# A change to a kernel

A Trainium2 kernel in raw Bass. Each change is traced through the code before it is run; then its result is given, and at the end why.

## The inputs

From the reference program:

~~~python
D_MODEL = 1024
BATCH = 1
SEQ = 1024
DEPTH = 1
D_MIX = D_MODEL
A_HEADS = 8
A_HEAD_DIM = 64
D_A = A_HEADS * A_HEAD_DIM
B_GROUPS = 8
B_GROUP_DIM = 64
D_B = B_GROUPS * B_GROUP_DIM
D_IN = 2 * D_A + D_B
CHUNK = 128
N_EXPERTS = 64
TOP_K = 8
N_EXPERT_GROUPS = 8
TOPK_GROUPS = 4
D_EXPERT = 256
D_SHARED = 256
ROUTED_SCALE = 2.5
EXPERT_BLOCK = 128
EPS = 1e-6
kernel_name = "hybrid_sgu_fnet_moe_encoder"
_drawn_inputs = setup_inputs
def setup_inputs(seed: int = 0) -> dict:
    key = jax.random.key(seed)
    ks = jax.random.split(key, 22)
    f32 = jnp.float32
    L = DEPTH
    def nrm(k, shape, scale):
        return jax.random.normal(k, shape, f32) * scale
    return {
        "x": jax.random.normal(ks[0], (BATCH, SEQ, D_MODEL), f32),
        "norm1_g": 1.0 + nrm(ks[1], (L, D_MODEL), 0.01),
        "w_in": nrm(ks[2], (L, D_MODEL, D_IN), D_MODEL ** -0.5),
        "sgu_ln_g": 1.0 + nrm(ks[3], (L, D_A), 0.01),
        "sgu_ln_b": nrm(ks[4], (L, D_A), 0.02),
        "w_spatial": nrm(ks[5], (L, A_HEADS, CHUNK, CHUNK), CHUNK ** -0.5),
        "b_spatial": 1.0 + nrm(ks[6], (L, A_HEADS, CHUNK), 0.01),
        "out_norm_a_g": 1.0 + nrm(ks[7], (L, D_A), 0.01),
        "out_norm_b_g": 1.0 + nrm(ks[8], (L, D_B), 0.01),
        "w_out": nrm(ks[9], (L, D_MIX, D_MODEL), D_MIX ** -0.5),
        "norm2_g": 1.0 + nrm(ks[10], (L, D_MODEL), 0.01),
        "w_router": nrm(ks[11], (L, D_MODEL, N_EXPERTS), D_MODEL ** -0.5),
        "router_bias": nrm(ks[12], (L, N_EXPERTS), 0.01),
        "w_gate": nrm(ks[13], (L, N_EXPERTS, D_MODEL, D_EXPERT), D_MODEL ** -0.5),
        "w_up": nrm(ks[14], (L, N_EXPERTS, D_MODEL, D_EXPERT), D_MODEL ** -0.5),
        "w_down": nrm(ks[15], (L, N_EXPERTS, D_EXPERT, D_MODEL), D_EXPERT ** -0.5),
        "ws_gate": nrm(ks[16], (L, D_MODEL, D_SHARED), D_MODEL ** -0.5),
        "ws_up": nrm(ks[17], (L, D_MODEL, D_SHARED), D_MODEL ** -0.5),
        "ws_down": nrm(ks[18], (L, D_SHARED, D_MODEL), D_SHARED ** -0.5),
        "final_norm_g": 1.0 + nrm(ks[19], (D_MODEL,), 0.01),
    }
def setup_inputs(seed=0):
    import zlib
    import numpy as np
    out = dict(_drawn_inputs(seed))
    spreads = {}
    factors = {}
    for name, (base, spread) in spreads.items():
        noise = np.random.default_rng([zlib.crc32(name.encode()), seed]).standard_normal(out[name].shape)
        drawn = base * np.exp(spread * noise) if base else spread * noise
        out[name] = __import__('jax').numpy.asarray(drawn.astype(out[name].dtype))
    for name, factor in factors.items():
        out[name] = (out[name] * factor).astype(out[name].dtype)
    return out
~~~

## The kernel

This version passes the check below. Parts that the changes do not touch are left out, as marked.

~~~python
from contextlib import ExitStack
import concourse.bass as bass
from concourse import mybir
P = 128
D = 1024
S = 1024
NC = S // P
KD = D // P
DA = 512
NH = 8
HD = DA // NH
NE = 64
# ... lines 13 to 37 left out
U32 = mybir.dt.uint32
R8 = 0.5 ** 0.5
HALF = NC // 2
LOW, SELF = HD // 2 - 1, 2
ROW_ORDER = [0, 1, 7, 2, 6, 3, 5, 4]
ROWS_AFTER = [1, 3, 5, 7, 8]
def build(nc, x, g1, w_in, ln_g, ln_b, wsT, bsT, ga, gb, w_out, g2, w_router, rbias, wg, wu, wd,
          sg, su, sd, dft_pos, dft_ch, gf, out, hn_d, y_d):
    ctx = ExitStack()
    with ctx:
        top = [nc.sbuf_base]
        def place(name, shape, dt, at=None):
            size = 2 if dt in (BF16, F16) else 4
            n = size
            for s in shape[1:]:
                n *= s
            n = (n + 31) // 32 * 32
            if at is None:
                at = top[0]
                top[0] += n
            return nc.alloc_sbuf_tensor_at(name, shape, dt, offset=at)
        base0 = top[0] = (top[0] + 63) // 64 * 64
        KB = 1024
        X_AT = base0
        T_AT = X_AT + 32 * KB
        W_AT = T_AT + 32 * KB
        U_AT = W_AT + 48 * KB
        V_AT = U_AT + 16 * KB
        Z_AT = V_AT + 16 * KB
        S_AT = Z_AT + 16 * KB
        D_AT = S_AT + 8 * KB
        R_AT = D_AT + 8 * KB
        top[0] = R_AT + 12 * KB
        xh = place("xh", [P, NC, D], F32, X_AT)
        T = place("T", [P, KD, S], F32, T_AT)
        w_in_sb = place("w_in_sb", [P, KD, 3 * DA], F32, W_AT)
        w_in_high = place("w_in_high", [P, KD, 2 * DA], F32R, X_AT)
        w_in_rest = place("w_in_rest", [P, KD, 3 * DA], F32R, W_AT)
        x_ring = place("x_ring", [P, 2, D], F32, Z_AT)
        xt_rest = place("xt_rest", [P, 2, KD, P], F32R, Z_AT + 8 * KB)
        xt_high = place("xt_high", [P, 2, KD, P], F32R, D_AT)
        w_out_sb = place("w_out_sb", [P, KD, D], F32, W_AT)
        w_out_high = [place("w_out_high0", [P, 4, D], F32R, U_AT), place("w_out_high1", [P, 4, D], F32R, Z_AT)]
        w_out_rest = place("w_out_rest", [P, KD, D], F32R, W_AT)
        cat_high = place("cat_high", [P, 2, KD, P], F32R, V_AT)
        cat_rest = place("cat_rest", [P, 2, KD, P], F32R, V_AT + 8 * KB)
        U = place("U", [P, 8, 4, P], F32, W_AT + 32 * KB)
        sgu_w = place("sgu_w", [P, 2, KD, F], F32, W_AT + 32 * KB)
        sgu_high = place("sgu_high", [P, 2, KD, F], F32R, X_AT)
        sgu_rest = place("sgu_rest", [P, 2, KD, F], F32R, W_AT + 32 * KB)
        sd_high = place("sd_high", [P, KF, D], F32R, X_AT + 16 * KB)
        hq_high = place("hq_high", [P, 3, KF, P], F32R, X_AT + 24 * KB)
        hq_rest = place("hq_rest", [P, 3, KF, P], F32R, X_AT + 28 * KB)
        xq_high = place("xq_high", [P, 2, KD, P], F32R, Z_AT)
        xq_rest = place("xq_rest", [P, 2, KD, P], F32R, Z_AT + 8 * KB)
        u_sb = place("u_sb", [P, NC, DA], F32, U_AT)
        v_sb = place("v_sb", [P, NC, DA], F32, V_AT)
        ab = place("ab", [P, 2, 4, 512], F32, V_AT)
        yb = place("yb", [P, NC, DA], F32, V_AT)
        zT = place("zT", [P, 4, S], F32, Z_AT)
        rows = place("rows", [P, 2, D], F32, S_AT)
        dt = place("dt", [P, 2, 4, P], F32, S_AT)
        V = place("V", [P, 2, 4, 2, P], F32, S_AT)
        dpos = place("dpos", [P, 2, HALF + 1, P], F32, D_AT)
        swap = place("swap", [P, P], F32, D_AT + 5 * KB)
        sd_w = place("sd_w", [P, KF, D], F32, D_AT)
        sd_rest = place("sd_rest", [P, KF, D], F32R, D_AT)
        g1_row = place("g1_row", [P, D], F32, R_AT)
        lng_row = place("lng_row", [P, DA], F32, R_AT + 4 * KB)
        lnb_row = place("lnb_row", [P, DA], F32, R_AT + 6 * KB)
        ga_row = place("ga_row", [P, DA], F32, R_AT + 8 * KB)
        gb_row = place("gb_row", [P, DA], F32, R_AT + 10 * KB)
        pick = [place("pick0", [P, 2, TOPK, P], F16, R_AT), place("pick1", [P, 2, TOPK, P], F16, R_AT + 6 * KB + 256)]
        rt_a = place("rt_a", [P, NC, NE], F32, R_AT + 4 * KB)
        count8 = place("count8", [P, TAB, TOPK], F16, W_AT)
        new_mark = place("new_mark", [P, 2, TAB, TOPK], F16, W_AT + 2176)
        hs2 = place("hs2", [P, 2, F], F32, W_AT + 10624)
        hh2 = place("hh2", [P, 2, F], F32, W_AT + 10624 + 2 * KB)
        Xg_first = place("Xg_first", [P, GATED], F32, W_AT + 16 * KB)
        mark = place("mark", [P, 4, TOPK, TAB], F16, W_AT + 16 * KB + GATED * 4)
        count_row = place("count_row", [P, TAB], F16, R_AT + 10 * KB + 768)
        copy_row = place("copy_row", [P, TAB], F32, R_AT + 11 * KB + 320)
        token = place("token", [P, NC], F32, R_AT + 11 * KB + 896)
        raw_gu = place("raw_gu", [P, 2, 2, KD, F], F32, U_AT)
        raw_dn = place("raw_dn", [P, 2, KF, D], F32, Z_AT)
        w_gu = place("w_gu", [P, 2, 2, 2, KD, F], F32R, X_AT)
        w_dn = place("w_dn", [P, 2, 2, KF, D], F32R, W_AT)
        Xg = place("Xg", [P, TURN, GATED], F32, W_AT + 32 * KB)
        xTh = place("xTh", [P, KD, P], F32R, R_AT)
        ob = place("ob", [P, TURN, D], F32, S_AT)
        xTl = place("xTl", [P, KD, P], F32R, R_AT + 4 * KB)
        g2_row = place("g2_row", [P, D], F32)
        idx_all = place("idx_all", [P, TAB], I32, top[0] - 4 * KB)
        row_all = place("row_all", [P, TAB], I32, top[0] - 3 * KB)
        le = place("le", [P, 4, NE], F32, top[0] - 2 * KB)
        dch = place("dch", [P, 3, 2, P], F32)
        C_AT = top[0] - 3 * KB
        scores = place("scores", [P, NC, NE], F32, C_AT)
        mask = place("mask", [P, NC, NE], BF16, C_AT + 2 * KB)
        hs = place("hs", [P, F], F32, C_AT)
        hh = place("hh", [P, F], F32, C_AT + KB)
        hTh = place("hTh", [P, KF, P], F32R, C_AT + 2 * KB)
        wsp = place("wsp", [P, NH, P], F32)
        M_AT = top[0] - 4 * KB
        rt_b = place("rt_b", [P, NC, NE], F32, M_AT + KB)
        slot8 = place("slot8", [P, NC, TOPK], F32, M_AT)
        item_i = place("item_i", [P, NC, TOPK], I32, M_AT + 256)
        item8 = place("item8", [P, NC, TOPK], F16, M_AT + 512)
        place8 = place("place8", [P, NC, TOPK], F16, M_AT + 768)
        m8 = place("m8", [P, 2, NG, 8], F32, M_AT)
        geq = place("geq", [P, 2, NG, TOPG], F32, M_AT + 512)
        gs = place("gs", [P, NC, NG], F32, M_AT + 768)
        gtop = place("gtop", [P, NC, 8], F32, M_AT + 3 * KB)
        gidx = place("gidx", [P, NC, 8], U32, M_AT + 3 * KB + 256)
        key_t = place("key_t", [NE, 4, NE], F32, M_AT)
        multi = place("multi", [NE, P], BF16, M_AT + 3 * KB + 768)
        etop = place("etop", [P, NC, 8], F32, M_AT + 3 * KB + 512)
        junk = place("junk", [P, D], BF16)
        bsp = place("bsp", [P, NH], F32)
        ident = place("ident", [P, P], F32)
        wr_sb = place("wr_sb", [P, KD, NE], F32)
        hTl = place("hTl", [P, KF, P], F32R, top[0] - 2 * KB)
        rb_row = place("rb_row", [P, NE], F32)
# ... lines 161 to 190 left out
        gf_row = place("gf_row", [P, D], F32, R_AT + 8 * KB)
# ... lines 192 to 194 left out
        ob_rest = [place("ob_rest0", [P, D], F32R, X_AT + 12 * KB), place("ob_rest1", [P, D], F32R, S_AT + 12 * KB),
# ... lines 196 to 217 left out
        s_bf, s_v, s_va, s_vd, s_y, s_sqb, s_rb, s_yb, s_tb, s_tbe = (sem(n) for n in (
# ... lines 219 to 414 left out
        def _(pe):
# ... lines 416 to 433 left out
                pe.wait_ge(s_xth, c + 1)
                pe.wait_ge(s_xtl, c + 1)
                if c == 0:
                    for k in range(KD):
                        if k == 4:
                            turn_x(1)
                        pe.wait_ge(s_wih, k + 1)
                        pe.wait_ge(s_wil, k + 1)
                        for half in range(2):
                            mm = z_a_products(c, half, k)
                            if k == KD - 1:
                                mm.then_inc(s_za, 1)
                    return
                for half in range(2):
                    if c >= 2:
                        pe.wait_ge(s_ge, 2 * (c - 2) + half + 1)
                    for k in range(KD):
                        mm = z_a_products(c, half, k)
                    mm.then_inc(s_za, 1)
            def z_b(g):
                th, et = g // 4, g % 4
                if g == 0:
                    pe.wait_ge(s_wib, 32)
                if g < 4:
                    pe.wait_ge(s_ge, 2 * (NC - 2) + g + 1)
                else:
                    pe.wait_ge(s_ze, g - 3)
                for k in range(KD):
                    mm = pe.matmul(ps[2 + g % 4][:, :], w_in_sb[:, k, 2 * DA + et * P:2 * DA + (et + 1) * P],
                                   T[:, k, th * 512:(th + 1) * 512], start=(k == 0), stop=(k == KD - 1))
                mm.then_inc(s_zb, 1)
            pe.wait_ge(s_cst, 1)
            turn_x(0)
            for c in range(NC):
                if 1 <= c < NC - 1:
                    turn_x(c + 1)
                z_a(c)
            for g in range(4):
                z_b(g)
            free4 = (0, 1, 6, 7)
            pe.wait_ge(s_vp, 2 * NC)
            pe.wait_ge(s_small, 16 * 9)
            for h in range(NH):
                if h >= 4:
                    pe.wait_ge(s_ya, h - 3)
                pe.matmul(ps[free4[h % 4]][:, :], wsp[:, h, :], v_sb[:, :, h * HD:(h + 1) * HD],
                          start=True, stop=True).then_inc(s_sg, 1)
            for g in range(4, 8):
                z_b(g)
            pe.wait_ge(s_ya, NH)
            for c in range(NC):
                pe.wait_ge(s_yn, c + 1)
                if c >= 4:
                    pe.wait_ge(s_tae, c - 3)
                for k in range(4):
                    tr = pe.transpose(ps[free4[c % 4]][:, k * P:(k + 1) * P], u_sb[:, c, k * P:(k + 1) * P], ident[:, :])
                tr.then_inc(s_ta, 1)
            terms = {0: [(0, 0)], 4: [(1, 0)], 1: [(2, 0), (3, 2)], 2: [(4, 0), (5, 2)], 3: [(6, 0), (7, 1)]}
# ... lines 492 to 502 stand in the diff
                        mm = pe.matmul(bank[:, (pair % 2) * 256:(pair % 2 + 1) * 256], U[:, a, pair, :],
                                       dch[:, m, :, :], start=(n == 0), stop=(n == len(terms[s0]) - 1))
                mm.then_inc(s_v, 1)
            def posn(s0):
                pe.wait_ge(s_va, s0 + 1)
                pe.wait_ge(s_vd, s0 + 1)
                if s0 < 2:
                    pe.wait_ge(s_tae, NC)
                else:
                    pe.wait_ge(s_yb, ROWS_AFTER[s0 - 2])
                for ri in range(2):
                    mm = pe.matmul(ps[s0 % 2][:, :], dpos[:, ri, s0, :], V[:, s0 % 2, :, ri, :],
                                   start=(ri == 0), stop=(ri == 1))
                mm.then_inc(s_y, 1)
            def turn_b(n):
                s0 = ROW_ORDER[n]
                pe.wait_ge(s_yb, n + 1)
                if n == 0:
                    pe.wait_ge(s_mk, CONSTS)
                if n >= 2:
                    pe.wait_ge(s_tbe, n - 1)
                for k in range(4):
                    block_, to = yb[:, s0, k * P:(k + 1) * P], ps[6 + n % 2][:, k * P:(k + 1) * P]
                    if s0 <= HALF:
                        tr = pe.transpose(to, block_, ident[:, :])
                    else:
                        tr = pe.matmul(to, block_, swap[:, :], start=True, stop=True)
                tr.then_inc(s_tb, 1)
            for s0 in range(HALF + 3):
                if s0 <= HALF:
                    chan(s0)
                if 1 <= s0 <= HALF + 1:
                    posn(s0 - 1)
                if s0 >= 2:
                    for n in range(ROWS_AFTER[s0 - 3] if s0 > 2 else 0, ROWS_AFTER[s0 - 2]):
                        turn_b(n)
            def w_o(c):
                if c == 0:
                    pe.wait_ge(s_woh, KD)
                    pe.wait_ge(s_wol, KD)
                    pe.wait_ge(s_yb, NC)
                pe.wait_ge(s_ch, c + 1)
                pe.wait_ge(s_cl, c + 1)
                if c >= 2:
                    pe.wait_ge(s_hx, 2 * (c - 1))
                for half in range(2):
                    cols_ = slice(half * 512, (half + 1) * 512)
                    for k in range(KD):
                        high, rest = w_out_high[k // 4][:, k % 4, cols_], w_out_rest[:, k, cols_]
                        products = ((cat_high, high), (cat_high, rest), (cat_rest, high))
                        for n, (x_, w_) in enumerate(products):
                            mm = pe.matmul(ps[2 * (c % 2) + half][:, :], x_[:, c % 2, k, :], w_,
                                           start=(k == 0 and n == 0), stop=(k == KD - 1 and n == 2))
                mm.then_inc(s_wo, 1)
            def turn_hn(c):
                pe.wait_ge(s_hn, c + 1)
                if c >= 1:
                    pe.wait_ge(s_t3a, c)
# ... lines 561 to 701 left out
            def gate_up(i, e, at):
# ... lines 703 to 705 left out
                for k in range(KD):
                    for x_, part in ((xTh, 0), (xTh, 1), (xTl, 0)):
                        mm = pe.matmul(ps[3][:, :], x_[:, k, :], w_gu[:, bass.ds(at, 1), part, :, k, :],
                                       start=(k == 0 and part == 0 and x_ is xTh), stop=(k == KD - 1 and x_ is xTl))
                mm.then_inc(s_gu, 1)
            def down(i, e, at, first=False):
# ... lines 712 to 716 left out
                for half in range(2):
                    for k in range(KF):
                        for h_, part in ((hTh, 0), (hTh, 1), (hTl, 0)):
                            mm = pe.matmul(ps[6 + half][:, :], h_[:, k, :],
                                           w_dn[:, bass.ds(at, 1), part, k, half * 512:(half + 1) * 512],
                                           start=(k == 0 and part == 0 and h_ is hTh), stop=(k == KF - 1 and h_ is hTl))
# ... lines 723 to 748 left out
            def last_rows(c, items):
                banks = ((0, 4), (1, 2), (3, 5), (6, 7))[c % 4]
                for half, bank in enumerate(banks):
                    for u in items:
                        for part, ob_ in enumerate((ob_high[:, u, :], ob_rest[u])):
                            mm = pe.matmul(ps[bank][:, :], onehot[u][:, c * P:(c + 1) * P],
                                           ob_[:, half * 512:(half + 1) * 512], start=(u == 0 and part == 0),
                                           stop=(u == TURN - 1 and part == 1))
# ... lines 757 to 790 left out
        def _(act):
# ... lines 792 to 845 left out
            def high_w_out(k):
                if k == 0:
                    act.wait_ge(s_wo_in, 32)
                    act.wait_ge(s_ta, NC)
                    act.wait_ge(s_bf, BUTTERFLY)
# ... lines 851 to 880 left out
            def high_sgu(pieces):
# ... lines 882 to 884 left out
                for m in pieces:
                    part = slice(m % 2 * 4, m % 2 * 4 + 4)
                    act.activation(sgu_high[:, m // 2, part, :], sgu_w[:, m // 2, part, :], ACT.Copy).then_inc(s_sgh, 1)
# ... lines 888 to 1091 left out
        def _(dv):
            def norm_x(c):
# ... lines 1094 to 1098 left out
                dv.scalar_tensor_tensor(out=rows[:, c % 2, :], in0=x_ring[:, c % 2, :], scalar=rs[:, 0, c:c + 1],
                                        in1=g1_row[:, :], op0=ALU.mult, op1=ALU.mult).then_inc(s_xs, 1)
            def evac_x(c):
                dv.wait_ge(s_t1, c + 1)
                dv.tensor_copy(T[:, 4:8, c * P:(c + 1) * P], ps[1 if c % 2 == 0 else 7][:, :].rearrange(
                    "p (k t) -> p k t", k=4)).then_inc(s_t1d, 1)
            def norm_v(c):
                dv.wait_ge(s_ge, 2 * c + 2)
                dv.bn_stats(bst[:, c, :], v_sb[:, c, :]).then_inc(s_ln, 1)
                dv.wait_ge(s_ln, 3 * c + 1)
                dv.bn_aggr(bag[:, c, :], bst[:, c, :]).then_inc(s_ln, 1)
                dv.wait_ge(s_lr, c + 1)
                dv.tensor_scalar(v_sb[:, c, :], v_sb[:, c, :], bag[:, c, 0:1], vr[:, c:c + 1], ALU.subtract,
                                 ALU.mult).then_inc(s_ln, 1)
            def rest_x(c):
                dv.wait_ge(s_xth, c + 1)
                if c >= 2:
                    dv.wait_ge(s_za, 2 * (c - 1))
                dv.tensor_tensor(xt_rest[:, c % 2, :, :], T[:, :, c * P:(c + 1) * P],
                                 xt_high[:, c % 2, :, :].bitcast(F32), ALU.subtract).then_inc(s_xtl, 1)
            norm_x(0)
            for c in range(NC):
                evac_x(c)
                rest_x(c)
                if c == 0:
                    for k in range(KD):
                        if k == 2:
                            norm_x(1)
                        dv.wait_ge(s_wih, k + 1)
                        dv.tensor_tensor(w_in_rest[:, k, 0:2 * DA], w_in_sb[:, k, 0:2 * DA],
                                         w_in_high[:, k, :].bitcast(F32), ALU.subtract).then_inc(s_wil, 1)
                if c + 2 < NC:
                    norm_x(c + 2)
                if c >= 1:
                    norm_v(c - 1)
            norm_v(NC - 1)
            dv.wait_ge(s_small, 16 * 9)
            for h in range(NH):
                dv.wait_ge(s_sg, h + 1)
                heads = u_sb[:, :, h * HD:(h + 1) * HD]
                dv.scalar_tensor_tensor(out=heads, in0=ps[(0, 1, 6, 7)[h % 4]][:, :].rearrange(
                    "p (c d) -> p c d", c=NC), scalar=bsp[:, h:h + 1], in1=heads, op0=ALU.add,
                    op1=ALU.mult).then_inc(s_ya, 1)
            for c in range(NC):
                dv.wait_ge(s_ra, c + 1)
                dv.scalar_tensor_tensor(out=u_sb[:, c, :], in0=u_sb[:, c, :], scalar=rs[:, 1, c:c + 1],
                                        in1=ga_row[:, :], op0=ALU.mult, op1=ALU.mult).then_inc(s_yn, 1)
            steps = [0]
            def fly(*instructions):
                for ins in instructions:
                    steps[0] += 1
                    ins.then_inc(s_bf, 1)
                dv.wait_ge(s_bf, steps[0])
            a, b = ab[:, 0, :, :], ab[:, 1, :, :]
            dif, tot = dt[:, 0, :, :], dt[:, 1, :, :]
            pair4 = lambda t: t.rearrange("p r (a q) -> p a r q", q=P)
            for et in range(4):
                dv.wait_ge(s_ze, 5 + et)
                near, far = zT[:, et, 0:512], zT[:, et, 512:1024]
                fly(dv.tensor_tensor(a[:, et, :], near, far, ALU.add),
# ... lines 1159 to 1171 stand in the diff
                return dv.scalar_tensor_tensor(out=by_pair(yb[:, ROW_ORDER[c], :])[:, :, to],
                                               in0=by_pair(ps[from_[0] % 2][:, :])[:, :, from_[1]],
                                               scalar=rs[:, 2, from_[0]:from_[0] + 1],
                                               in1=by_pair(gb_row[:, :])[:, :, to], op0=ALU.mult, op1=ALU.mult)
            low, own, high = slice(0, 2 * LOW), slice(2 * LOW, 2 * LOW + 2 * SELF), slice(2 * LOW + 2 * SELF, P)
            for s0 in range(HALF + 2):
                if s0 <= HALF:
                    dv.wait_ge(s_v, s0 + 1)
                    if s0 >= 2:
                        dv.wait_ge(s_y, s0 - 1)
                    dv.tensor_copy(V[:, s0 % 2, 2:4, :, :], ps[3 + 2 * (s0 % 2)][:, :].rearrange(
                        "p (r i q) -> p r i q", r=2, i=2)).then_inc(s_vd, 1)
                if s0 >= 1:
                    r = s0 - 1
                    dv.wait_ge(s_rb, r + 1)
                    n = ROWS_AFTER[r - 1] if r else 0
                    normed(n, slice(0, P), (r, slice(0, P))).then_inc(s_yb, 1)
                    if 1 <= r < HALF:
                        normed(n + 1, low, (r, high))
                        normed(n + 1, own, (r, own))
                        normed(n + 1, high, (r, low)).then_inc(s_yb, 1)
                    if r < KD // 2:
                        for k in (2 * r, 2 * r + 1):
                            dv.wait_ge(s_woh, k + 1)
                            dv.tensor_tensor(w_out_rest[:, k, :], w_out_sb[:, k, :],
                                             w_out_high[k // 4][:, k % 4, :].bitcast(F32), ALU.subtract).then_inc(s_wol, 1)
            def rest_cat(c):
                dv.wait_ge(s_ch, c + 1)
                if c >= 2:
                    dv.wait_ge(s_wo, c - 1)
                dv.tensor_tensor(cat_rest[:, c % 2, :, :], T[:, :, c * P:(c + 1) * P],
                                 cat_high[:, c % 2, :, :].bitcast(F32), ALU.subtract).then_inc(s_cl, 1)
            count = [0]
            def step(ins):
                count[0] += 1
                ins.then_inc(s_rv, 1)
                dv.wait_ge(s_rv, count[0])
            def many(instructions):
                for ins in instructions:
                    count[0] += 1
                    ins.then_inc(s_rv, 1)
                dv.wait_ge(s_rv, count[0])
            def rest_sgu(pieces):
                for m in pieces:
                    dv.wait_ge(s_sgh, m + 1)
                    part = slice(m % 2 * 4, m % 2 * 4 + 4)
                    dv.tensor_tensor(sgu_rest[:, m // 2, part, :], sgu_w[:, m // 2, part, :],
                                     sgu_high[:, m // 2, part, :].bitcast(F32), ALU.subtract).then_inc(s_sgl, 1)
            def rest_sd():
                for k in range(KF):
                    dv.wait_ge(s_sgh, 4 + k + 1)
                    dv.tensor_tensor(sd_rest[:, k, :], sd_w[:, k, :], sd_high[:, k, :].bitcast(F32),
                                     ALU.subtract).then_inc(s_sgl, 1)
            def rest_x(c):
                dv.wait_ge(s_ch, NC + c + 1)
                high, rest = shared_x(c)
                dv.tensor_tensor(rest, T[:, :, c * P:(c + 1) * P], high.bitcast(F32), ALU.subtract).then_inc(s_cl, 1)
            def shared_h(c):
# ... lines 1230 to 1232 left out
                dv.tensor_tensor(hh2[:, c % 2, :], hs2[:, c % 2, :], ps[2 + c % 2][:, F:2 * F], ALU.mult).then_inc(s_hm, 1)
            def shared_rest_h(c):
                dv.wait_ge(s_hqh, c + 1)
                dv.tensor_tensor(hq_rest[:, c % 3, :, :], ps[1][:, 0:KF * P].rearrange("p (k t) -> p k t", k=KF),
                                 hq_high[:, c % 3, :, :].bitcast(F32), ALU.subtract).then_inc(s_hql, 1)
            def rest_gu(at, e, parts):
                for m in parts:
                    dv.wait_ge(s_hg, e * GU_PARTS + m + 1)
                    dv.tensor_tensor(gu_part(w_gu[:, :, 1, :, :, :], at, m), gu_part(raw_gu, at, m),
                                     gu_part(w_gu[:, :, 0, :, :, :], at, m).bitcast(F32), ALU.subtract).then_inc(s_lg, 1)
            def rest_dn(at, e):
                for k in range(KF):
                    dv.wait_ge(s_hd, e * KF + k + 1)
                    dv.tensor_tensor(w_dn[:, bass.ds(at, 1), 1, k, :], raw_dn[:, bass.ds(at, 1), k, :],
                                     w_dn[:, bass.ds(at, 1), 0, k, :].bitcast(F32), ALU.subtract).then_inc(s_ld, 1)
            wide = [P, NC, NE]
            def route(c):
                dv.wait_ge(s_sc, c + 1)
                r = c % 2
                step(dv.tensor_tensor(rt_a[:, c, :], scores[:, c, :], rb_row[:, :], ALU.add))
                many(dv.max(m8[:, r, g, :], rt_a[:, c, g * GE:(g + 1) * GE]) for g in range(NG))
                step(dv.tensor_tensor(gs[:, c, :], m8[:, r, :, 0], m8[:, r, :, 1], ALU.add))
# ... lines 1255 to 1260 left out
                step(dv.tensor_scalar(gs[:, c, :], gm[:, c, :], 1.0, BIG, ALU.subtract, ALU.mult))
                by_group = lambda t: t[:, c, :].rearrange("p (g e) -> p g e", g=NG)
                step(dv.tensor_tensor(by_group(rt_b), by_group(rt_a), gs[:, c, :, None].to_broadcast([P, NG, GE]),
                                      ALU.add))
# ... lines 1265 to 1270 left out
            for c in range(NC + 1):
                if c < NC:
                    dv.wait_ge(s_wo, c + 1)
                    dv.wait_ge(s_x[c], 32)
                    for half in range(2):
                        piece = xh[:, c, half * 512:(half + 1) * 512]
                        dv.tensor_tensor(piece, ps[2 * (c % 2) + half][:, :], piece, ALU.add).then_inc(s_hx, 1)
# ... lines 1278 to 1289 left out
                if c < NC:
# ... lines 1291 to 1294 left out
                    dv.scalar_tensor_tensor(out=rows[:, c % 2, :], in0=xh[:, c, :], scalar=rs[:, 3, c:c + 1],
                                            in1=g2_row[:, :], op0=ALU.mult, op1=ALU.mult).then_inc(s_hn, 1)
# ... lines 1297 to 1306 left out
            step(dv.tensor_tensor(rt_a[:, :, :], scores[:, :, :], mask[:, :, :], ALU.mult))
            step(dv.tensor_reduce(gsum[:, :], rt_a[:, :, :], AX.X, ALU.add))
            step(dv.reciprocal(grec[:, :], gsum[:, :]))
            step(dv.tensor_scalar(grec[:, :], grec[:, :], RSCALE, None, ALU.mult))
            step(dv.tensor_tensor(rt_a[:, :, :], rt_a[:, :, :], grec[:, :, None].to_broadcast(wide), ALU.mult))
            dv.sem_inc(s_gates, 1)
            step(dv.tensor_tensor(identb[:, :], triI[:, :], tri[0:NE, 0:NE], ALU.subtract))
            step(dv.tensor_scalar(pidx1[:, :], pidx[:, :], 1.0, None, ALU.add))
# ... lines 1315 to 1317 left out
            for j in range(1, MAXCH):
                step(dv.scalar_tensor_tensor(out=nch[:, j:j + 1], in0=ps[0][0:NE, 0:1], scalar=float(P * j),
                                             in1=nch[:, j - 1:j], op0=ALU.is_gt, op1=ALU.add))
# ... lines 1321 to 1328 left out
            many((dv.tensor_scalar(n_multi, ps[5][0:NE, 8 + 2 * NE:9 + 2 * NE], 1.0, None, ALU.max),
                  dv.tensor_scalar(kinds[:, 2:3], ps[5][0:NE, 8 + 2 * NE:9 + 2 * NE], -1.0, float(NE), ALU.mult, ALU.add),
                  dv.tensor_tensor(key_t[:, 0, :], count_row[0:NE, 0:NE], before, ALU.subtract)))
            step(dv.tensor_scalar(n_single, kinds[:, 2:3], 1.0, None, ALU.max))
            many((dv.tensor_scalar(key_t[:, 0, :], key_t[:, 0, :], 0.5, n_multi, ALU.add, ALU.mult),
                  dv.tensor_scalar(key_t[:, 1, :], before, n_single, None, ALU.mult)))
            step(dv.scalar_tensor_tensor(out=key_t[:, 1, :], in0=key_t[:, 1, :], scalar=0.25, in1=key_t[:, 0, :],
                                         op0=ALU.add, op1=ALU.subtract))
            step(dv.tensor_tensor(key_t[:, 1, :], key_t[:, 1, :], is_multi, ALU.mult))
            step(dv.tensor_tensor(key_t[:, 0, :], key_t[:, 0, :], key_t[:, 1, :], ALU.add))
            step(dv.tensor_tensor(key_t[:, 2, :], key_t[:, 0, :], ident[0:NE, 0:NE], ALU.mult))
            step(dv.tensor_reduce(kinds[:, 3:4], key_t[:, 2, :], AX.X, ALU.add))
# ... lines 1341 to 1348 left out
            step(dv.tensor_tensor(le[:, 1, :], le[:, 0, :], le[:, 2, :], ALU.mult))
            step(dv.tensor_reduce(cols[:, 8:9], le[:, 0, :], AX.X, ALU.add))
            step(dv.scalar_tensor_tensor(out=le[:, 0, :], in0=ps[0][:, 144 + 2 * NE:144 + 3 * NE], scalar=pidx1[:, 0:1],
                                         in1=count_row[:, 0:NE], op0=ALU.is_equal, op1=ALU.mult))
            step(dv.tensor_reduce(cols[:, 2:3], le[:, 0, :], AX.X, ALU.add))
# ... lines 1354 to 1357 left out
            step(dv.tensor_tensor(cols[:, 6:7], cols[:, 4:5], cols[:, 5:6], ALU.mult))
            step(dv.tensor_tensor(cols[:, 7:8], cols[:, 0:1], cols[:, 0:1], ALU.add))
            step(dv.tensor_tensor(cols[:, 1:2], cols[:, 7:8], cols[:, 6:7], ALU.add))
# ... lines 1361 to 1363 left out
            step(dv.tensor_scalar(ends[0:1, 0:1], ps[0][0:1, 144 + 3 * NE:145 + 3 * NE], 1.0, 1.0 / TURN, ALU.add, ALU.mult))
            many((dv.tensor_scalar(ends[0:1, 1:2], ends[0:1, 0:1], 1.0, None, ALU.subtract),
                  dv.tensor_scalar(ends[0:1, 2:3], ends[0:1, 0:1], float(TURN), 1.0, ALU.mult, ALU.subtract),
                  dv.tensor_scalar(ends[0:1, 4:5], ends[0:1, 0:1], 2.0, None, ALU.subtract)))
            step(dv.tensor_tensor(le[:, 3, :], le[:, 2, :], ps[0][:, 144 + NE:144 + 2 * NE], ALU.subtract))
            step(dv.tensor_scalar(le[:, 3, :], le[:, 3, :], float(P), None, ALU.mult))
            step(dv.scalar_tensor_tensor(out=rt_b[:, :, :], in0=ps[4][:, :].rearrange("p (c e) -> p c e", c=NC),
                                         scalar=1.0, in1=le[:, 3:4, :].to_broadcast(wide), op0=ALU.add, op1=ALU.add))
            step(dv.tensor_tensor(rt_b[:, :, :], rt_b[:, :, :], mask[:, :, :], ALU.mult))
            many(dv.max(slot8[:, c, :], rt_b[:, c, :]) for c in range(NC))
            step(dv.tensor_scalar(item_i[:, :, :], slot8[:, :, :], 1.0 / P, 0.5 + 0.5 / P, ALU.mult, ALU.subtract))
            step(dv.tensor_copy(item8[:, :, :], item_i[:, :, :]))
            step(dv.scalar_tensor_tensor(out=place8[:, :, :], in0=item8[:, :, :], scalar=-float(P), in1=slot8[:, :, :],
                                         op0=ALU.mult, op1=ALU.add))
# ... lines 1378 to 1407 left out
            dv.tensor_scalar(idx_all[:, :], ps[5][:, 0:TAB], float(FAR), dump[:, 0:1], ALU.add, ALU.min).then_inc(s_idx, 1)
            dv.wait_ge(s_idx, 1)
            dv.tensor_tensor(row_all[:, :], idx_all[:, :], copy_row[:, :], ALU.add).then_inc(s_idx, 1)
# ... lines 1411 to 1415 left out
            def gated_h(i, u):
# ... lines 1417 to 1419 left out
                dv.scalar_tensor_tensor(out=hh[:, :], in0=hs[:, :], scalar=gate[:, u:u + 1],
                                        in1=ps[3][:, F:2 * F], op0=ALU.mult, op1=ALU.mult).then_inc(s_h, 1)
            def rest_xT(i):
                for half in range(2):
                    dv.wait_ge(s_xa, 2 * i + half + 1)
                    part = slice(half * 4, half * 4 + 4)
                    dv.tensor_tensor(xTl[:, part, :], ps[1 + half][:, :].rearrange("p (k t) -> p k t", k=4),
                                     xTh[:, part, :].bitcast(F32), ALU.subtract).then_inc(s_xd, 1)
            def rest_h(i):
                dv.wait_ge(s_he, i + 1)
                dv.tensor_tensor(hTl[:, :, :], ps[5][:, 0:KF * P].rearrange("p (k t) -> p k t", k=KF),
                                 hTh[:, :, :].bitcast(F32), ALU.subtract).then_inc(s_hl, 1)
# ... lines 1432 to 1435 left out
            def rest_ob(u):
                dv.wait_ge(s_obh, u + 1)
                dv.tensor_tensor(ob_rest[u][:, :], ob[:, u, :], ob_high[:, u, :].bitcast(F32), ALU.subtract).then_inc(s_obl, 1)
# ... lines 1439 to 1478 left out
            dv.tensor_tensor(ob_rest[TURN - 1][:, :], ps_out[:, :], ob_high[:, TURN - 1, :].bitcast(F32),
                             ALU.subtract).then_inc(s_obl, 1)
            def both_copies(c):
                dv.wait_ge(s_x[c], 64)
                dv.tensor_tensor(ya_in[:, c, :], ya_in[:, c, :], yb_in[:, c, :], ALU.add).then_inc(s_both, 1)
            def add_last(c):
# ... lines 1485 to 1489 left out
                for half, bank in enumerate(((0, 4), (1, 2), (3, 5), (6, 7))[c % 4]):
                    piece = ya_in[:, c, half * 512:(half + 1) * 512]
                    ins = dv.tensor_tensor(piece, ps[bank][:, :], piece, ALU.add)
# ... lines 1493 to 1498 left out
            for c in range(NC):
# ... lines 1500 to 1502 left out
                dv.scalar_tensor_tensor(out=ya_in[:, c, :], in0=ya_in[:, c, :], scalar=rs[:, 4, c:c + 1],
                                        in1=gf_row[:, :], op0=ALU.mult, op1=ALU.mult).then_inc(s_of, 1)
        @block.gpsimd
        def _(gp):
# ... lines 1507 to 1531 left out
            def inverse_root(dst, src, done):
                roots[0] += 1
                gp.tensor_scalar(dst, src, EPS, None, ALU.add).then_inc(s_eps, 1)
# ... lines 1535 to 1541 left out
            for step_ in range(NC + 1):
# ... lines 1543 to 1552 left out
                gp.tensor_tensor(v_sb[:, c, :], v_sb[:, c, :], lng_row[:, :], ALU.mult).then_inc(s_vp, 1)
                gp.wait_ge(s_vp, 2 * c + 1)
                gp.tensor_tensor(v_sb[:, c, :], v_sb[:, c, :], lnb_row[:, :], ALU.add).then_inc(s_vp, 1)
# ... lines 1556 to 1591 left out
            def add_rows(i, u, turn):
# ... lines 1593 to 1601 left out
                    gp.wait_ge(s_add[0], 16 * turn + 16)
                gp.sem_inc(s_turn, 1)
                gp.indirect_dma_start(out=y_d[:, :], out_offset=bass.IndirectOffsetOnAxis(ap=idxs[:, u:u + 1], axis=0),
                                      in_=ob[:, u, :], in_offset=None, compute_op=ALU.add,
                                      bounds_check=top_dump).then_inc(s_add[u], 16)
            def item(i, u, turn):
                keep_gate(i + 1, (u + 1) % TURN)
                gather(i + 1 + TURN, (u + 1) % TURN)
                if not (isinstance(i, int) and i == 0):
                    add_rows(i - 1, (u - 1) % TURN, turn if u else turn - 1)
            def turn_of_items(turn):
                for u in range(TURN):
                    item(turn * TURN + u, u, turn)
            gp.wait_ge(s_hst[0], 16 * 4)
            gp.wait_ge(s_hst[1], 16 * 4)
            gp.wait_ge(s_gst, 32)
            gp.wait_ge(s_tab, 1)
            gp.wait_ge(s_idx, 2)
            gp.wait_ge(s_dz, 32)
            gather(0, 0)
            gp.wait_ge(s_q, NC)
            for i in range(1, TURN):
                gather(i, i)
            keep_gate(0, 0)
            gather(TURN, 0)
            gp.iota(tok_row[:, :], pattern=[[1, S]], base=0, channel_multiplier=0,
                    allow_small_or_imprecise_dtypes=True).then_inc(s_tok, 1)
            gp.wait_ge(s_yst[0], 16 * 4)
            gp.wait_ge(s_yst[1], 16 * 2)
            gp.wait_ge(s_yst[2], 16 * 2)
            gp.wait_ge(s_shst[0], 16 * 4)
            gp.wait_ge(s_shst[1], 16 * 4)
            turn_of_items(0)
            with gp.Fori(1, last_turn(gp)) as t:
                turn_of_items(t)
            two_less = turns_less(gp, 4, 2)
            first = (two_less + 1) * TURN
            gp.wait_ge(s_tok, 1)
            def rows_of(u):
                gp.tensor_copy(slot_col[:, u:u + 1], idx_all[:, bass.ds(first + u, 1)]).then_inc(s_col, 1)
                gp.wait_ge(s_col, u + 1)
                gp.tensor_scalar(onehot[u][:, :], tok_row[:, :], slot_col[:, u:u + 1], None, ALU.is_equal).then_inc(s_oh, 1)
            keep_gate(first + 1, 1)
            add_rows(two_less * TURN + (TURN - 1), TURN - 1, two_less)
            gathers = turns(gp)
            gp.wait_ge(s_ga[0], gathers * 16 + 16)
            rows_of(0)
            rows_of(1)
            keep_gate(first + 2, 2)
            rows_of(2)
            for c in range(2, NC):
                gp.wait_ge(s_x[c], 48)
                if c == 2:
                    for u in range(TURN):
                        n = last_turn(gp)
                        gp.wait_ge(s_add[u], n * 16)
                        gp.sem_inc(s_turn, 1)
                gp.dma_start(ya_in[:, c, :], yv2[c], accum_op=ALU.add).then_inc(s_yl[c], 16)
# ... lines 1660 to 1665 stand in the diff
        eng.wait_ge(semaphore, value)
_INS = ["x", "norm1_g", "w_in", "sgu_ln_g", "sgu_ln_b", "w_spatial", "b_spatial", "out_norm_a_g", "out_norm_b_g",
        "w_out", "norm2_g", "w_router", "router_bias", "w_gate", "w_up", "w_down", "ws_gate", "ws_up", "ws_down"]
def channel_order():
    import numpy as np
    one = np.arange(1, HD // 2)
    groups = HD * np.arange(P // HD)[:, None]
    own = groups + np.array([0, HD // 2])
    return np.concatenate([(groups + one).ravel(), own.ravel(), (groups + HD - one).ravel()])
def dft_tables():
    import numpy as np
    q = np.arange(P)[:, None, None]
    s = NC * np.arange(P)[None, None, :] + np.arange(NC)[None, :, None]
    th = 2 * np.pi * ((q * s) % S) / S
    pos = np.stack([np.cos(th), np.sin(th)], axis=1)[:, :, :NC // 2 + 1] / 256.0
    k = np.arange(64)
    th = 2 * np.pi * (np.outer(k, k) % 64) / 64
    C = np.kron(np.eye(2), np.cos(th))
    Sn = np.kron(np.eye(2), np.sin(th))
    ch = np.stack([np.stack([C, -Sn], 1), np.stack([Sn, C], 1), np.stack([-Sn, -C], 1)], 1)
    ch = np.ascontiguousarray(ch[..., channel_order()])
    return pos.astype(np.float32), ch.astype(np.float32)
def kernel(**inputs):
    import numpy as np
    import concourse.bacc as bacc
    from concourse.bass_utils import run_bass_kernel_spmd as run
    nc = bacc.Bacc("TRN2", target_bir_lowering=False, num_devices=1)
    a = {k: np.asarray(inputs[k])[0] for k in _INS}
    a["final_norm_g"] = np.asarray(inputs["final_norm_g"])
    a["w_spatial"] = np.ascontiguousarray(a["w_spatial"].transpose(0, 2, 1))
    a["b_spatial"] = np.ascontiguousarray(a["b_spatial"].T)
    a["dft_pos"], a["dft_ch"] = dft_tables()
    a["out_norm_b_g"] = np.ascontiguousarray(a["out_norm_b_g"].reshape(-1, P)[:, channel_order()].reshape(-1))
    rows = DA + np.arange(DA).reshape(-1, P)[:, channel_order()].reshape(-1)
    a["w_out"] = np.ascontiguousarray(a["w_out"][np.concatenate([np.arange(DA), rows])])
    order = _INS + ["dft_pos", "dft_ch"]
    order.insert(len(_INS), "final_norm_g")
    h = {k: nc.dram_tensor("in_" + k, a[k].shape, F32, kind="ExternalInput").ap() for k in order}
    out = nc.dram_tensor("result", (S, D), F32, kind="ExternalOutput").ap()
    hn_d = nc.dram_tensor("hn_rows_dram", (S, GATED), F32, kind="Internal").ap()
    y_d = nc.dram_tensor("y_rows_dram", (2 * ROWS, D), F32, kind="Internal").ap()
    build(nc, h["x"], h["norm1_g"], h["w_in"], h["sgu_ln_g"], h["sgu_ln_b"], h["w_spatial"], h["b_spatial"],
          h["out_norm_a_g"], h["out_norm_b_g"], h["w_out"], h["norm2_g"], h["w_router"], h["router_bias"],
          h["w_gate"], h["w_up"], h["w_down"], h["ws_gate"], h["ws_up"], h["ws_down"], h["dft_pos"], h["dft_ch"],
          h["final_norm_g"], out, hn_d, y_d)
    r = run(nc, [{"in_" + k: np.ascontiguousarray(a[k]) for k in order}], core_ids=[0])
    return r.results[0]["result"].reshape(1, S, D)
~~~

## The check

Each version is built for the chip and then run in the instruction-level simulator with its race detector on. The run must end, and the outputs must be finite and agree with the reference within bounds. A version can fail by a data race, a semaphore race, a deadlock, NaN or inf, wrong values, a read of memory that it has not written, or a refusal by the build. The simulator fills memory that was never written with NaN and refuses most reads of bytes that still belong to an earlier tile. The race detector takes semaphore waits and drains, with what follows from them, as order. Queue order serves between TensorE's matmuls and transposes, except in the row-tile case below; on another engine it does not order a compute instruction's write after an earlier compute instruction's read, whatever the distance. It also counts as data races, when nothing orders them, two engines on one PSUM bank and 32-partition quadrant, reads included; two matmuls from different row tiles of one tiling mode into one bank and quadrant; and two Pool instructions in which different Q7 cores both read or both write the same 16 partitions, the cores being counted from each operand's start partition. A wait on an engine's compute instruction covers its earlier compute instructions. Most reads of SBUF or PSUM bytes last written under another tensor's name are refused, padding included.

## Change 1, to the kernel above

~~~diff
--- before.py
+++ after.py
@@ -492,11 +492,11 @@
             def chan(s0):
                 if s0 < 2:
                     pe.wait_ge(s_ze, 8)
-                    pe.wait_ge(s_bf, BUTTERFLY)
                     pe.wait_ge(s_dft, 48)
                 else:
                     pe.wait_ge(s_va, s0 - 1)
                     pe.wait_ge(s_vd, s0 - 1)
+                pe.wait_ge(s_bf, TERMS_AFTER[s0])
                 for pair in range(4):
                     bank = ps[2 + 2 * (s0 % 2) + pair // 2]
                     for n, (a, m) in enumerate(terms[s0]):
@@ -1159,13 +1159,16 @@
                     dv.tensor_tensor(b[:, et, :], near, far, ALU.subtract))
                 fly(dv.tensor_tensor(dif[:, et, :], b[:, et, 128:256], b[:, et, 384:512], ALU.subtract),
                     dv.tensor_tensor(tot[:, et, :], b[:, et, 128:256], b[:, et, 384:512], ALU.add))
-            fly(dv.tensor_tensor(U[:, 4:6, :, :], pair4(a[:, :, 0:256]), pair4(a[:, :, 256:512]), ALU.subtract),
-                dv.tensor_tensor(U[:, 6:8, :, :], pair4(a[:, :, 0:256]), pair4(a[:, :, 256:512]), ALU.add))
-            fly(dv.tensor_tensor(U[:, 0, :, :], U[:, 6, :, :], U[:, 7, :, :], ALU.add),
-                dv.tensor_tensor(U[:, 1, :, :], U[:, 6, :, :], U[:, 7, :, :], ALU.subtract))
-            fly(*(dv.scalar_tensor_tensor(out=U[:, j + im, :, :], in0=part, scalar=r, in1=b[:, :, 256 * im:256 * im + 128],
-                                          op0=ALU.mult, op1=ALU.add)
-                  for j, r in ((2, R8), (6, -R8)) for im, part in ((0, dif), (1, tot))))
+            def turned(j, r):
+                fly(*(dv.scalar_tensor_tensor(out=U[:, j + im, :, :], in0=part, scalar=r,
+                                              in1=b[:, :, 256 * im:256 * im + 128], op0=ALU.mult, op1=ALU.add)
+                      for im, part in ((0, dif), (1, tot))))
+            fly(dv.tensor_tensor(U[:, 6:8, :, :], pair4(a[:, :, 0:256]), pair4(a[:, :, 256:512]), ALU.add))
+            fly(dv.tensor_tensor(U[:, 0, :, :], U[:, 6, :, :], U[:, 7, :, :], ALU.add))
+            turned(2, R8)
+            fly(dv.tensor_tensor(U[:, 4:6, :, :], pair4(a[:, :, 0:256]), pair4(a[:, :, 256:512]), ALU.subtract))
+            fly(dv.tensor_tensor(U[:, 1, :, :], U[:, 6, :, :], U[:, 7, :, :], ALU.subtract))
+            turned(6, -R8)
             assert steps[0] == BUTTERFLY
             def normed(c, to, from_):
                 by_pair = lambda t: t.rearrange("p (r q) -> p r q", q=P)
@@ -1660,6 +1663,7 @@
             for c in range(NC):
                 rstd(4, c, s_sqf, s_rf)
 BUTTERFLY = 24
+TERMS_AFTER = [18, 20, 21, 24, 22]
 CONSTS = 15
 def after(eng, semaphore, value):
     if not isinstance(value, int) or value > 0:
~~~

### Trace

1. The diff, hunk by hunk.
 - Hunk 1, `chan(s0)` on the tensor queue: the wait `s_bf >= BUTTERFLY`, made for s0 < 2, becomes `s_bf >= TERMS_AFTER[s0]` for every s0. It touches semaphore `s_bf`, reads of `U`, and PSUM banks 2 to 5.
 - Hunk 2, the Vector butterfly tail: the three `fly` groups become six, in a new order. It touches `U`, `a`, `b`, `dif`, `tot` and `s_bf`.
 - Hunk 3: the constant `TERMS_AFTER = [18, 20, 21, 24, 22]`.

2. Counts on `s_bf`. Each et trip makes two `fly` calls of two instructions, so four trips give 16. The new tail then runs:
 - U[6:8] gives 17 and U[0] gives 18.
 - `turned(2, R8)` writes U[2] and U[3], giving 20.
 - U[4:6] gives 21 and U[1] gives 22.
 - `turned(6, -R8)` writes U[6] and U[7], giving 24.
 The line `assert steps[0] == BUTTERFLY` holds at 24.

3. Does each channel row wait for its own terms? `terms` gives:
 - s0=0 reads U0, ready at 18.
 - s0=1 reads U2 and U3, ready at 20.
 - s0=2 reads U4 and U5, ready at 21.
 - s0=3 reads U6 and U7 in final form, ready at 24.
 - s0=4 reads U1, ready at 22.
 The table matches entry by entry. Within a pair, the waits at 20 and 24 need both increments. The wait at 18 follows Vector's own wait at 17, and Vector is the only printed incrementer. This closes the semaphore-race question.

4. Is U6/U7 overwritten too early? The sums in U6 and U7 are read by U0 (18) and U1 (22). `turned(6, -R8)` comes after `dv.wait_ge(s_bf, 22)`, because every `fly` ends in its own wait. The tensor engine reads U6 and U7 only in chan(3), behind 24. While chan(0) reads U0, Vector writes U2 to U7 and U1, which are separate blocks. Closed.

5. Shapes and operands. U[:, 0, :, :] is [P, 4, 128]. The `in1` slice `b[:, :, 256*im:256*im+128]` is [P, 4, 128], as are `dif` and `tot`. The scalars are immediates, and all operands are fp32 in SBUF. The expressions equal the old ones, so the values are the same: 2+im with R8 and 6+im with -R8. Closed.

6. `U` lies over `w_in_sb`: U is at W_AT+32 KB to W_AT+48 KB, and z_b reads `w_in_sb` up to 48 KB. The first U write still follows the et=3 wait `s_ze >= 8`, so all eight z_b groups have been evacuated. Closed.

7. PSUM banks. chan(0) writes banks 2 and 3, chan(1) banks 4 and 5. Both still wait for `s_ze >= 8`, so those banks' earlier results have been evacuated. From s0=2, `s_va` and `s_vd >= s0-1` release the banks. Closed. No cycle arises either: the butterfly tail waits only on `s_bf`, so 24 is reached without the tensor engine.

8. The old wait of 24 also stood in front of everything that follows `s_v`. Which buffers did it protect besides U? The consumers of chan(0) write `V`: Vector writes `V[:, s0 % 2, 2:4, :, :]` with `s_vd`, and the pairs 0 and 1 half goes with `s_va`. The placements are:
 - `dt = place("dt", [P, 2, 4, P], F32, S_AT)`, which is 2*4*128*4 = 4096 bytes. `dif` is bytes 0 to 2047 and `tot` is 2048 to 4095.
 - `V = place("V", [P, 2, 4, 2, P], F32, S_AT)`. Slot 0 is 4*2*128*4 = 4096 bytes, at the same S_AT.
 So V[:, 0, 0:2] lies exactly on `dif`, and V[:, 0, 2:4] exactly on `tot`.

9. Vector's own V copy for s0=0 comes after the whole butterfly in its program, behind the last `fly` wait of 24. That half is safe against `tot`.

10. The other half belongs to `s_va`. No printed Vector line writes V[:, 0:2] or increments `s_va`, and the Trainium skill's PSUM page bars GpSimd and DMA from PSUM. So the Scalar engine evacuates bank 2 into V[:, 0, 0:2], that is, onto `dif`. That copy needs `s_v >= 1`, and `s_v` reaches 1 when chan(0) completes.

11. Before the change, `s_v >= 1` implied `s_bf >= 24`, so both `turned` reads of `dif` were complete. Now `s_v >= 1` implies only 18. At that point Vector still has these reads of `dif` ahead:
 - instruction 19, `turned(2, R8)` with im=0, reads `dif` into U[2];
 - instruction 23, `turned(6, -R8)` with im=0, reads `dif` into U[6].
 Nothing on the path butterfly 18 → chan(0) → `s_v` 1 → Scalar copy orders the copy after 23.

12. Could another wait on the Scalar queue cover it? The one printed is in `high_w_out(k)`: at k == 0 it waits `act.wait_ge(s_bf, BUTTERFLY)`. If `high_w_out(0)` ran before the first V copy, that copy would be behind 24 and the hazard would close. The Scalar loop that calls it is among the left-out lines, so the order is not visible. Its first printed consumers are the `s_woh` waits that Vector meets at s0=1 (r=0), after its V copy for s0=0. They do not require the call before the first V copy. Explicit but redundant waits also occur here: `w_o(0)` waits `s_yb >= NC` although `turn_b(7)` already did. So the wait in `high_w_out` does not establish where the call stands.

13. Slot 1 and later trips. V[:, 1] is S_AT+4 KB to 8 KB, clear of `dt`. V[:, 0] for s0=2 follows chan(2), reached only with `s_vd >= 1`, which Vector raises after 24. `yb` lies over `ab`, but its printed writes are Vector's own, after 24. `w_out_high1` at Z_AT has its explicit wait for 24. So only the s0=0 Scalar copy is exposed.

14. Weighing. The terms table, values and bank use hold. The exposed access is the first Scalar copy into V slot 0 against the two remaining reads of `dif`: a write on one engine after reads on another, with no printed order once the wait drops from 24 to 18. Absent a covering wait in the left-out Scalar lines, the detector reports it as a data race before wrong values can be compared. A pass would need `high_w_out(0)` or a like wait ahead of the first V copy. The forecast is a data race on the bytes shared by `dt` and `V`.

Verdict before the run: it fails with a data race (chance of passing: 36 in 100).

### Result

The version failed with a data race.

~~~text
RaceCondition: Single-core race (core 0)
WRITE(V_79) without proper synchronization with prior op READ(dt_78) which is DVE instruction #91, but this WRITE is only synchronized with DVE instructions through #90.
Prior Instruction I-6529 : DVE TensorScalarPtr wait:S[butterfly]>=18 out=[dt.float32@U_63_set+1024:[[4096, 128], [1, 512]]] in=[dt.float32@dt_78_set:[[1024, 128], [1, 512]], 0.7071067811865476, dt.float32@ab_74_set+2048:[[4096, 128], [512, 4], [1, 128]]] op0=AluOpType.mult reverse0=False op1=AluOpType.add reverse1=False apply_transpose=False is_tensor_scalar_addr=False is_scalar_tensor_tensor=True is_tensor_tensor_scan=False negate_second_output=False  update:S[butterfly]++1
Current Instruction I-4881 : ACT Activation wait:S[V_done]>=1 out=[dt.float32@V_79_set:[[2048, 128], [1, 512]]] in=[dt.float32@ps2_set:[[512, 128], [1, 512]], 0, 1, 0] func=ActivationFunctionType.Copy  update:S[V_evac_act]++1
~~~

## Trying a fix

Steps 8 to 11 found this. The prior READ(dt_78), DVE #91 behind butterfly>=18, is count 19 in `turned(2, R8)`. The current ACT copy, behind V_done>=1, writes slot 0 of V_79. `dif` needs bytes outside V; count 23 reads it too. `tot` stays.

~~~diff
--- before.py
+++ after.py
@@ -1151,5 +1151,5 @@
                 dv.wait_ge(s_bf, steps[0])
             a, b = ab[:, 0, :, :], ab[:, 1, :, :]
-            dif, tot = dt[:, 0, :, :], dt[:, 1, :, :]
+            dif, tot = T[:, 4, 0:512].rearrange("p (a q) -> p a q", q=P), dt[:, 1, :, :]
             pair4 = lambda t: t.rearrange("p r (a q) -> p a r q", q=P)
             for et in range(4):
~~~

The Scalar copy no longer meets `dif`. `T[:, 4, 0:512]` is 2048 bytes; z_b groups 0 to 3 alone read it late, and `s_ze >= 5` puts them behind. The `turn_b` results likely return to `T[:, 4:8]`, but only after `s_yb >= 1`, past count 24. Risks are a left-out user of those bytes and a second race uncovered by the lower wait. The printed order makes a pass likely. Chance of passing: 85 in 100.

The patched version passed the check.

The pass confirms that the race on `dif` is gone with all of `TERMS_AFTER` kept; the patched version was not run on a chip. The patch cures the fault, adds no wait and gives up no part of the change. The return of `turn_b` results to `T[:, 4:8]` was a guess at left-out lines. `tot` still shares bytes with `V` and is safe because Vector's copy follows count 24.

## Why change 1 failed

The rule comes from the check: semaphore waits and drains, with what follows from them, give the order between engines. Before the change `chan(0)` waited for `BUTTERFLY`, 24, so `s_v` implied that every read of `dt` was over. A chip has the same hazard: the Trainium skill's architecture page says that the engines run in parallel and that unsynchronised concurrent access to the same memory is a real hazard.

The trace in hindsight. Steps 8 to 11 decided it: the overlap of `dt` with `V`, and the drop of the order behind `s_v` from 24 to 18.

Step 10 inferred the Scalar engine from the printed lines and the PSUM access rule; the message confirms it with `ACT Activation` and `V_evac_act`. Step 12 left open whether `high_w_out(0)` ran first. The message settles that no covering wait stood before the copy. The patched version moved `dif` alone, and its pass supports steps 3 to 7 and step 13, which found no other fault.

To carry over. When a wait is split into smaller counts so that a consumer starts earlier, check every buffer the old count protected through later engines, including scratch that shares bytes with the consumer's outputs, not only the operands the consumer reads.
